# A change to a kernel

A Trainium2 kernel in Tile. Each change is traced through the code before it is run; then its result is given, and at the end why.

## The inputs

From the reference program:

~~~python
D_MODEL = 1024
BATCH = 1
SEQ = 512
DEPTH = 1
D_MIX = D_MODEL
HEAD_DIM = 64
N_Q_HEADS = 8
N_KV_HEADS = 2
Q_PER_KV = N_Q_HEADS // N_KV_HEADS
D_ATTN = N_Q_HEADS * HEAD_DIM
D_CONV = D_MIX - D_ATTN
CONV_WIDTH = 31
WINDOW = 128
BLOCK = 128
N_BUCKETS = 32
MAX_EXACT = N_BUCKETS // 2
MAX_DISTANCE = 128
D_FF = int(math.ceil(8 * D_MODEL / 3 / 256) * 256)
EPS = 1e-6
D_Q = N_Q_HEADS * HEAD_DIM
D_KV = N_KV_HEADS * HEAD_DIM
D_IN = D_Q + 2 * D_KV + 2 * D_CONV
A_GROUPS = 4
A_GROUP_DIM = 128
A_WIDTH = A_GROUPS * A_GROUP_DIM
CHUNK = 128
N_HEADS = 4
HEAD_DIM_2 = 128
B_WIDTH = N_HEADS * HEAD_DIM_2
KV_LATENT = 256
ROT_DIM = HEAD_DIM_2 // 4
IDX_HEADS = 4
IDX_DIM = 64
IDX_ROT = IDX_DIM // 4
TOPK_MAX = 256
Q_BLOCK = 128
ROPE_THETA = 500000.0
N_BRANCHES = 2
PEER_HEADS = 8
PEER_KEY_DIM = 256
PEER_HALF = PEER_KEY_DIM // 2
N_KEYS = 128
N_EXPERTS = N_KEYS * N_KEYS
PEER_TOPK = 16
PEER_BLOCK = 128
IN_WIDTH = sum(SPLITS)
_drawn_inputs = setup_inputs
def setup_inputs(seed=0):
    out = dict(first_inputs(seed))
    for name, value in second_inputs(seed + 1).items():
        if name != "x":
            out[name + "_2"] = value
    return out
def setup_inputs(seed=0):
    import zlib
    import numpy as np
    out = dict(_drawn_inputs(seed))
    spreads = {}
    factors = {'conv_ln_b': 3.159,
     'attn_sinks': 7.174,
     'norm1_g_2': 5.615,
     'v_norm_g_2': 25.198,
     'v_norm_b_2': 24.584,
     'spatial_b_2': 2.785,
     'kv_norm_g_2': 8.0,
     'q_norm_g_2': 8.0,
     'k_norm_g_2': 8.0,
     'norm2_g_2': 56.396}
    for name, (base, spread) in spreads.items():
        noise = np.random.default_rng([zlib.crc32(name.encode()), seed]).standard_normal(out[name].shape)
        drawn = base * np.exp(spread * noise) if base else spread * noise
        out[name] = __import__('jax').numpy.asarray(drawn.astype(out[name].dtype))
    for name, factor in factors.items():
        out[name] = (out[name] * factor).astype(out[name].dtype)
    return out
~~~

## The kernel

This version passes the check below. Parts that the changes do not touch are left out, as marked.

~~~python
import math
from contextlib import ExitStack
import numpy as np
import concourse.bass as bass
import concourse.tile as tile
from concourse import mybir
from concourse._compat import with_exitstack
F32 = mybir.dt.float32
F32R = mybir.dt.float32r
F16 = mybir.dt.float16
BF16 = mybir.dt.bfloat16
I32 = mybir.dt.int32
U32 = mybir.dt.uint32
AF = mybir.ActivationFunctionType
OP = mybir.AluOpType
AX = mybir.AxisListType
PSUM = bass.MemoryType.PSUM
DRAM = bass.MemoryType.DRAM
EPS = 1e-6
NEG = -1.0e30
GBUFS = 4
R_US = 2.1
TOP_US = 4.0
G1_US = 0.9
G_US = 2.4
NSPILL = 100
N_PE_TAPS = (0, 0, 0, 8)
N_GATE = 5
SA_BUFS = 4
CONV_US = 4.4
ATT_US = 2.0
ATT2_US = 1.0
TOPK_US = 3.2
ATT3_US = 4.0
N_HEAD = 3
N_RES = 2
N_U = 320
SPAIR = [N_HEAD + i for i in range(64 - N_HEAD) if i * NSPILL // 2 // (64 - N_HEAD) != (i + 1) * NSPILL // 2 // (64 - N_HEAD)]
SPILL = [2 * p + j for p in SPAIR for j in range(2)]
MAGIC = 1.5 * 2.0 ** 23
def _two_pi():
    c1 = 6.28125
    c2 = math.floor((2 * math.pi - c1) * 2.0 ** 19) / 2.0 ** 19
    return c1, c2, float(np.float32(2 * math.pi - c1 - c2))
TWO_PI = _two_pi()
PI_LO = float(np.nextafter(np.float32(math.pi), np.float32(0)))
@with_exitstack
def tile_layers(ctx: ExitStack, tc: tile.TileContext, A: dict, out: bass.AP):
    nc = tc.nc
    V, S, T, G = nc.vector, nc.scalar, nc.tensor, nc.gpsimd
    def pool(name, bufs=1, stack=ctx, **kw):
        return stack.enter_context(tc.tile_pool(name=name, bufs=bufs, **kw))
    consts = pool("consts")
    keep = pool("keep")
    ring = pool("ring")
    small = pool("small", bufs=4)
    ps = pool("ps", bufs=4, space=PSUM)
    def bank(tag):
        return ps.tile([128, 512], F32, tag=tag, name="bank_" + tag)
    h = [keep.tile([128, 1024], F32, name=f"h{tb}") for tb in range(4)]
    nc.sync.dma_start(h[0], A["x"][0, 0:128, :])
    cst = consts.tile([128, CST_W], F32)
    nc.sync.dma_start(h[1], A["x"][0, 128:256, :])
    ident = cst[:, C_ID:C_ID + 128]
    neghalf = consts.tile([128, 16], F32)
    G.memset(neghalf, -0.5)
    ones = consts.tile([128, 128], F32)
    G.memset(ones, 1.0)
    oneD = consts.tile([128, 128], F32)
    G.memset(oneD, 1.0 / 512)
    gvec = A["gvec"]
    def bcast_row(pl, src, off, n, name):
        t = pl.tile([128, n], F32, name=name)
        nc.scalar.dma_start(t, bass.AP(tensor=src.tensor, offset=src.offset + off, ap=[[0, 128], [1, n]]))
        return t
    cos = consts.tile([128, 4, 48], F32, name="cos")
    sin = consts.tile([128, 4, 48], F32, name="sin")
    def rope_tables():
        with ExitStack() as st:
            wk = pool("rope", stack=st)
            pi32 = wk.tile([128, 4], I32, name="pi32")
            nc.gpsimd.dma_start(pi32, A["positions_2"].rearrange("o (b p) -> p (o b)", p=128), allow_slow_non_contiguous=True)
            pf = wk.tile([128, 4], F32, name="pf")
            V.tensor_copy(pf, pi32)
            ang = wk.tile([128, 4, 48], F32, name="ang")
            inv = cst[:, C_INV:C_INV + 48]
            V.tensor_tensor(ang, pf[:, :, None].to_broadcast([128, 4, 48]), inv[:, None, :].to_broadcast([128, 4, 48]), op=OP.mult)
            nr = wk.tile([128, 4, 48], F32, name="nr")
# ... lines 89 to 97 left out
    pace = [None]
    lead = [None]
    normed = [None]
    turned = [None]
    def order(ins):
        return tc.issue_after(ins) if ins is not None else ExitStack()
    def unit(src, n=1024, after=(None, None)):
        raw = ring.tile([128, 1024], F32, tag="raw", name="raw", bufs=4)
        nc.sync.dma_start(raw[:, :n], src[:, :n])
        hi = ring.tile([128, 1024], F32R, tag="whi", name="whi", bufs=4)
        lo = ring.tile([128, 1024], F32R, tag="wlo", name="wlo", bufs=4)
        with order(after[0]):
            lead[0] = S.copy(hi[:, :n], raw[:, :n]).ins
        with order(after[1]):
            pace[0] = V.tensor_tensor(lo[:, :n], raw[:, :n], hi[:, :n].bitcast(F32), op=OP.subtract).ins
        return hi, lo
    wt = A["wt"]
    wpos = [0]
    def next_unit(n=1024, after=(None, None)):
        u = unit(wt[wpos[0]], n, after)
        wpos[0] += 1
        return u
    def split(hi, lo, src):
        a = S.copy(hi, src).ins
        return a, V.tensor_tensor(lo, src, hi.bitcast(F32), op=OP.subtract).ins
    def mm3(o, lh, ll, rh, rl, start, stop):
        T.matmul(o, lh, rh, start=start, stop=False)
        T.matmul(o, lh, rl, start=False, stop=False)
        T.matmul(o, ll, rh, start=False, stop=stop)
    def rsqrt(ssq, scale, shape, after=None):
        r = small.tile(shape, F32, name="rstd", tag=f"rstd{shape[1]}")
        with order(after):
            V.tensor_scalar(r, ssq, scale, EPS, op0=OP.mult, op1=OP.add)
        G.tensor_tensor(r, r, neghalf[:, :shape[1]], op=OP.pow)
        return r
    def norm(wk, src, g_b, xs=None, after=(None, None)):
        ssq = small.tile([128, 1], F32, name="ssq")
        if xs is None:
            xs = wk.tile([128, 1024], F32, name="xs", tag="xs", bufs=2)
        with order(after[0]):
            S.activation(xs, src, AF.Square, accum_out=ssq)
        r = rsqrt(ssq, 1.0 / 1024, [128, 1], after[1])
        normed[0] = V.scalar_tensor_tensor(xs, src, r, g_b, op0=OP.mult, op1=OP.mult).ins
        return xs
    def to_T(xs, hi, lo, tb):
        for hf in range(2):
            pt = bank("b")
            for k in range(4):
                T.transpose(pt[:, k * 128:(k + 1) * 128], xs[:, (hf * 4 + k) * 128:(hf * 4 + k + 1) * 128], ident)
            turned[0] = split(hi[:, tb, hf * 4:hf * 4 + 4, :], lo[:, tb, hf * 4:hf * 4 + 4, :],
                              pt.rearrange("p (k t) -> p k t", k=4))
    def proj_T(u, xhi, xlo, nk=8, c0=0, o=None):
        o = bank("a") if o is None else o
        for k in range(nk):
            mm3(o, u[0][:, c0 + k * 128:c0 + (k + 1) * 128], u[1][:, c0 + k * 128:c0 + (k + 1) * 128],
                xhi[:, :, k, :], xlo[:, :, k, :], k == 0, k == nk - 1)
        return o
    def proj_tok(os, chi, clo, tbs, ntot, start_k, us, kper, ncol):
        for j, u in enumerate(us):
            for tb in tbs:
                for kk in range(kper):
                    k = start_k + j * kper + kk
                    if k >= ntot:
                        continue
                    mm3(os[tb][:, :ncol], chi(tb, k), clo(tb, k), u[0][:, kk * ncol:(kk + 1) * ncol],
                        u[1][:, kk * ncol:(kk + 1) * ncol], k == 0, k == ntot - 1)
    def proj_first(xhi, xlo, res, after=lambda i: (None, None), n=4):
        us = []
        for hf in range(2):
            for i in range(n):
                if hf == 0:
                    us.append(next_unit(after=after(i)))
                    res.append(bank("a"))
                for k in range(8):
                    mm3(res[i][:, hf * 256:(hf + 1) * 256], us[i][0][:, k * 128:(k + 1) * 128], us[i][1][:, k * 128:(k + 1) * 128],
                        xhi[:, 2 * hf:2 * hf + 2, k, :], xlo[:, 2 * hf:2 * hf + 2, k, :], k == 0, k == 7)
            yield 0.0
    def chain(*gs):
        for g_ in gs:
            yield from g_
    def zipped(*gs):
        gs = list(gs)
        while gs:
            for g_ in list(gs):
                t = next(g_, None)
                if t is None:
                    gs.remove(g_)
                else:
                    yield t
    def advance(gen, us):
        while us > 0:
            c = next(gen, None)
            if c is None:
                return 0.0
            if c == 0.0:
                return 0.0
            us -= c
        return us
    def transition(wk, src, nk, gp, gn, xhi, xlo, first, after=None, pre=None):
        hi, lo = src
# ... lines 198 to 200 left out
        ssq = [small.tile([128, 2], F32, name=f"ssqo{tb}", bufs=2) for tb in range(4)]
        def sumsq(o, tb, hf):
            S.activation(xhi[:, tb, 4 * hf:4 * hf + 4, :], o.rearrange("p (k t) -> p k t", k=4), AF.Square,
                         accum_out=ssq[tb][:, hf:hf + 1])
# ... lines 205 to 207 left out
        for tb in range(4):
# ... lines 209 to 217 left out
        for tb in range(4):
# ... lines 219 to 221 left out
            if gp is not None:
                sumsq(os1[tb], tb, 1)
                s1 = small.tile([128, 1], F32, name="ssq1")
                V.tensor_tensor(s1, ssq[tb][:, 0:1], ssq[tb][:, 1:2], op=OP.add)
                r = rsqrt(s1, 1.0 / 1024, [128, 1])
                xs = wk.tile([128, 1024], F32, name="xs", tag="xs", bufs=2)
# ... lines 228 to 241 left out
    cathi = pc.tile([128, 4, 8, 128], F32R, name="cathi")
    catlo = pc.tile([128, 4, 8, 128], F32R, name="catlo")
    stx = ExitStack()
    px1 = pool("x1", stack=stx)
    xhi = px1.tile([128, 4, 8, 128], F32R, name="xhi")
    xlo = px1.tile([128, 4, 8, 128], F32R, name="xlo")
    with ExitStack() as st:
# ... lines 249 to 251 left out
        S.activation(small.tile([128, 1], F32, name="warm"), neghalf[:, 0:1], AF.Square)
        pr = []
        first = proj_first(xhi, xlo, pr, lambda i: turned[0] if i else (None, normed[0]), 2)
        for tb in range(4):
# ... lines 256 to 262 left out
    with ExitStack() as st:
        pa = pool("b1a", stack=st)
        wk = pool("b1wk", stack=st)
        cw = pa.tile([128, 4, 34], F32, name="cw")
# ... lines 267 to 269 left out
        acc = [pa.tile([128, 512], F32, name=f"acc{c}") for c in range(4)]
        def conv(c, a_ps, g_ps):
            sg = wk.tile([128, 512], F32, name="sg", bufs=2)
            S.activation(sg, g_ps, AF.Tanh, scale=0.5)
            hc = wk.tile([128, 542], F32, name="hc", bufs=3)
# ... lines 275 to 278 left out
            if npe:
                cp = bank("b")
                last = pace[0]
                for j in range(npe):
                    dg = wk.tile([128, 128], F32, name="dg", bufs=3)
# ... lines 284 to 287 left out
            def taps():
                if not npe:
                    S.activation(ac, hc[:, 30:542], AF.Identity, bias=cw[:, c, 31:32], scale=cw[:, c, 30:31])
                for j in range(npe, 31 if npe else 30):
                    V.scalar_tensor_tensor(ac, hc[:, j:j + 512], cw[:, c, j:j + 1], ac, op0=OP.mult, op1=OP.add)
                    yield 0.7
# ... lines 294 to 302 left out
        cst1 = pt_.tile([128, 384], F32, name="cst1")
        nc.gpsimd.dma_start(cst1, A["cst1"])
        sink = pa.tile([128, 8], F32, name="sink")
        nc.gpsimd.dma_start(sink, bass.AP(tensor=A["attn_sinks"].tensor, offset=A["attn_sinks"].offset, ap=[[0, 128], [1, 8]]))
        rb = pt_.tile([32, 8], F32, name="rb")
        nc.gpsimd.dma_start(rb, A["rel_bias"])
        oh = pt_.tile([32, 383], F32, name="oh")
# ... lines 310 to 312 left out
        bsb = pt_.tile([8, 383], F32, name="bsb")
        S.copy(bsb, bps[:8, :383])
        dpool = pool("b1d", stack=st, space=DRAM)
        bdr = dpool.tile([8, 383], F32, name="bdr")
        nc.gpsimd.dma_start(bdr, bsb)
        bias = pa.tile([128, 8, 256], F32, name="bias")
# ... lines 319 to 321 left out
        for j in range(4):
            rev = pt_.tile([128, 2, 256], F32, name="rev", bufs=2)
# ... lines 324 to 330 left out
        qT = pa.tile([128, 4, 512], F32, name="qT")
        kT = pa.tile([128, 512], F32, name="kT")
        vT = pa.tile([128, 512], F32, name="vT")
# ... lines 334 to 340 left out
        vt = pa.tile([128, 4, 128], F32, name="vt")
        S.copy(vt, vps.rearrange("p (b d) -> p b d", b=4))
        def att1(b):
            k0 = 0 if b else 128
            sas = [at.tile([128, 4, 256], F32, name="sa", bufs=SA_BUFS) for _ in range(2)]
# ... lines 346 to 357 left out
            for n in range(2):
                sa, sk = sas[n], sink[:, n * 4:n * 4 + 4]
                m = small.tile([128, 4], F32, name="m")
                V.tensor_reduce(m, sa[:, :, k0:], axis=AX.X, op=OP.max)
                V.tensor_tensor(m, m, sk, op=OP.max)
                nm = small.tile([128, 4], F32, name="nm")
                V.tensor_scalar(nm, m, -1.0, None, op0=OP.mult)
                es = small.tile([128, 4], F32, name="es")
                V.tensor_tensor(es, sk, m, op=OP.subtract)
                S.activation(es, es, AF.Exp)
                den = small.tile([128, 4], F32, name="den")
# ... lines 369 to 377 left out
                for kb in kbs:
# ... lines 379 to 381 left out
                    pT = at.tile([128, 512], F32, name="pT", bufs=2)
# ... lines 383 to 388 left out
        av = chain(zipped(att1(0), att1(1)), zipped(att1(2), att1(3)))
# ... lines 390 to 414 left out
        for c in range(4):
            V.tensor_tensor(acc[c], acc[c], mu, op=OP.subtract)
            sq = wk.tile([128, 512], F32, name="sg", bufs=2)
# ... lines 418 to 420 left out
        v4 = small.tile([128, 4], F32, name="v4")
        V.tensor_reduce(v4, var[:, 0:16].rearrange("p (c b) -> p b c", c=4), axis=AX.X, op=OP.add)
        r4 = rsqrt(v4, 1.0, [128, 4])
        S.activation(small.tile([128, 1], F32, name="warm"), r4[:, 0:1], AF.Silu)
        rdg = wk.tile([128, 4, 128], F32, name="rdg")
        for tb in range(4):
# ... lines 427 to 430 left out
        for c in range(4):
            V.tensor_tensor(acc[c], acc[c], rs, op=OP.mult)
            sl = wk.tile([128, 512], F32, name="sg", bufs=2)
# ... lines 434 to 443 left out
    xhi = px2.tile([128, 4, 8, 128], F32R, name="xhi")
    xlo = px2.tile([128, 4, 8, 128], F32R, name="xlo")
# ... lines 446 to 448 left out
        transition(wk, src1, 8, 1, 2, xhi, xlo, proj_first(xhi, xlo, pr), pre=(os0, 2))
# ... lines 450 to 452 left out
    hdhi = pc.tile([128, 22, 512], F32R, name="hdhi")
    hdlo = pc.tile([128, 22, 512], F32R, name="hdlo")
    with ExitStack() as st:
        wk = pool("ffs", stack=st)
        for f in range(22):
# ... lines 458 to 462 left out
            sg = wk.tile([128, 512], F32, name="sg", bufs=2)
# ... lines 464 to 471 left out
    xhi = px3.tile([128, 4, 8, 128], F32R, name="xhi")
    xlo = px3.tile([128, 4, 8, 128], F32R, name="xlo")
# ... lines 474 to 476 left out
    def index_proj():
        us = [next_unit(870 if j < 2 else 580) for j in range(3)]
        for tb in range(4):
            ios.append(bank("a"))
            proj_tok(ios, chi, clo, [tb], 8, 0, us, 3, 290)
            if tb == 2:
                yield
        yield
# ... lines 485 to 491 left out
    yahi = b2.tile([128, 4, 4, 128], F32R, name="yahi")
    yalo = b2.tile([128, 4, 4, 128], F32R, name="yalo")
    qT2 = b2.tile([128, 4, 512], F32, name="qT2")
    kT2 = b2.tile([128, 512], F32, name="kT2")
    vv = b2.tile([128, 4, 128], F32, name="vv")
    masks = [cst[:, C_CAUS:C_CAUS + 128]] + [b2.tile([128, (b + 1) * 128], F32, name=f"mask{b}") for b in range(1, 4)]
    gts = b2.tile([128, 2 * N_GATE, 512], F32, name="gts")
# ... lines 499 to 502 left out
    idx = [pi.tile([128, 580], F32, name=f"idx{tb}") for tb in range(4)]
    kvg = bcast_row(pi, A["gsm"], 0, 256, "kvg")
    qkg = bcast_row(pi, A["gsm"], 256, 256, "qkg")
    def rope(x, tb, off, half, nh):
        r = 2 * half
        cb = cos[:, tb, off:off + r][:, None, :].to_broadcast([128, nh, r])
        sb = sin[:, tb, off:off + r][:, None, :].to_broadcast([128, nh, r])
        tc_ = wk.tile([128, nh, r], F32, name="rc", tag="rc")
        ts_ = wk.tile([128, nh, r], F32, name="rs", tag="rs")
        V.tensor_tensor(tc_, x[:, :, 0:r], cb, op=OP.mult)
        V.tensor_tensor(ts_, x[:, :, 0:r], sb, op=OP.mult)
        V.tensor_tensor(x[:, :, 0:half], tc_[:, :, 0:half], ts_[:, :, half:r], op=OP.subtract)
        V.tensor_tensor(x[:, :, half:r], tc_[:, :, half:r], ts_[:, :, 0:half], op=OP.add)
    qiT = pi.tile([128, 2, 512], F32, name="qiT")
    kiT = pi.tile([128, 512], F32, name="kiT")
    wi = pi.tile([128, 4, 4], F32, name="wi")
    def index_block(tb):
        x5 = idx[tb][:, 256:576].rearrange("p (n d) -> p n d", n=5)
        rope(x5, tb, 32, 8, 5)
        kk = wk.tile([128, 2, 64], F32, name="kk")
# ... lines 523 to 533 left out
        for h2 in range(2):
# ... lines 535 to 538 left out
            for hh in range(2):
                rl = wk.tile([128, 512], F32, name="rl", bufs=2)
# ... lines 541 to 548 left out
    for tb in range(4):
        S.copy(idx[tb][:, 0:290], ios[tb][:, :290])
    us = [next_unit(870 if j < 2 else 580) for j in range(3)]
    for tb in range(4):
# ... lines 553 to 556 left out
    def topk(b):
        sc = masks[b]
        for r_ in range(16):
            m8 = small.tile([128, 8], F32, name="m8")
            V.max(out=m8, in_=sc)
            V.match_replace(out=sc, in_to_replace=m8, in_values=sc, imm_value=-3.3e38)
            yield 2 * (60 + 128 * (b + 1)) / 960
        V.tensor_scalar(sc, sc, -3.2e38, NEG, op0=OP.is_gt, op1=OP.mult)
        yield 0.4
    def att2s():
        for b in range(4):
            yield from att2(b)
    tk = chain(topk(1), topk(2), topk(3), att2s())
    d = 0.0
    cnhi = pi.tile([128, 4, 2, 128], F32R, name="cnhi")
    cnlo = pi.tile([128, 4, 2, 128], F32R, name="cnlo")
    ukv = next_unit(512)
    for tb in range(4):
        ckv = idx[tb][:, 0:256]
        cn = wk.tile([128, 256], F32, name="cn")
        s1 = small.tile([128, 1], F32, name="ssq1")
        S.activation(cn, ckv, AF.Square, accum_out=s1)
        r = rsqrt(s1, 1.0 / 256, [128, 1])
        V.scalar_tensor_tensor(cn, ckv, r, kvg, op0=OP.mult, op1=OP.mult)
# ... lines 581 to 589 left out
    for tb in range(4):
# ... lines 591 to 595 left out
        qk = wk.tile([128, 5, 128], F32, name="qk", bufs=2)
        s5 = small.tile([128, 5], F32, name="s5")
# ... lines 598 to 606 left out
        S.activation(uTs[tb], proj_T(next_unit(), xhi, xlo, o=bank("b")), AF.Gelu_apprx_tanh)
# ... lines 608 to 619 left out
    ybhi = pat.tile([128, 4, 4, 128], F32R, name="ybhi")
    yblo = pat.tile([128, 4, 4, 128], F32R, name="yblo")
    sta = ExitStack()
    wa = pool("b2aw", stack=sta, side="right")
    def att2(b):
        n = (b + 1) * 128
        sa = wa.tile([128, 4, 512], F32, name="sa", bufs=1)
# ... lines 627 to 631 left out
        nm = small.tile([128, 4], F32, name="nm4")
        V.tensor_reduce(nm, sa[:, :, :n], axis=AX.X, op=OP.max)
        V.tensor_scalar(nm, nm, -1.0, None, op0=OP.mult)
        den = small.tile([128, 4], F32, name="den4")
# ... lines 636 to 643 left out
        for kb in range(b + 1):
# ... lines 645 to 647 left out
            pT = wa.tile([128, 512], F32, name="pT", bufs=2)
# ... lines 649 to 656 left out
    wsT = wk.tile([128, 4, 128], F32, name="wsT")
# ... lines 658 to 661 left out
    bs = wk.tile([1, 512], F32, name="bs")
# ... lines 663 to 668 left out
    for tb in range(4):
        gv = wk.tile([128, 512], F32, name=f"gv{tb}")
        S.activation(gv, vbk[tb], AF.Gelu_apprx_tanh)
        bst = small.tile([128, 6], F32, name="bst")
        V.bn_stats(bst, gv)
        mv = small.tile([128, 2], F32, name="mv")
# ... lines 675 to 677 left out
        V.tensor_tensor(gv, gv, vg, op=OP.mult)
        V.tensor_tensor(gv, gv, vb, op=OP.add)
        vn.append(gv)
    def gate(dst):
        S.activation(dst, proj_T(next_unit(), xhi, xlo), AF.Tanh, scale=0.5)
# ... lines 683 to 689 left out
        for tb in range(4):
# ... lines 691 to 693 left out
        V.tensor_tensor(uT, uT, zb, op=OP.mult)
# ... lines 695 to 706 left out
    with ExitStack() as st:
        wk = pool("b2m", stack=st)
        mgr = [wk.tile([128, 512], F32, name=f"mg{m}") for m in range(8)]
        for m in range(8):
            if m < N_GATE:
                t1, t2 = gts[:, 2 * m, :], gts[:, 2 * m + 1, :]
            else:
                t1, t2 = [wk.tile([128, 512], F32, name=f"gx{j}", bufs=2) for j in range(2)]
# ... lines 715 to 730 left out
    xhi8 = px.tile([128, 8, 512], F32R, name="xhi")
    xlo8 = px.tile([128, 8, 512], F32R, name="xlo")
    xhi = xhi8.rearrange("p k (b t) -> p b k t", b=4)
    xlo = xlo8.rearrange("p k (b t) -> p b k t", b=4)
    hn3 = h[0]
    hn2 = h[1]
    gidx2 = px.tile([128, 64], I32, name="gidx2")
    ga2 = px.tile([128, 64], F32, name="ga2")
    gidx = px.tile([128, 128], I32, name="gidx")
    ggate = px.tile([128, 128], F32, name="ggate")
    ga = px.tile([128, 128], F32, name="ga")
    pg = pool("pg", side="right")
    gres = []
    drp = pool("peerd", space=DRAM)
    h_dram = drp.tile([3, 128, 1024], F32, name="h_dram")
    g_dram = drp.tile([16 - N_RES, 128, 24, 8, 16], F32, name="g_dram")
    a_dram = drp.tile([32, 128, 4, N_U], F32, name="a_dram")
    def xs4(tb):
        if tb < 3:
            nc.scalar.dma_start(h_dram[tb], h[tb])
        return (None, None, hn2, hn3)[tb]
    pr4 = []
    with ExitStack() as st:
        wk = pool("tr3", stack=st)
        transition(wk, (lambda tb, k: mghi[:, tb, k, :], lambda tb, k: mglo[:, tb, k, :]), 8, None, 5, xhi, xlo,
                   proj_first(xhi, xlo, pr4), xs4)
    stx.close()
    nc.scalar.dma_start(hn2[0:64], hn2[64:128])
    def u_block(i1, ap, tag):
        u = unit(A["ut"][i1])
        o = bank(tag)[:, :N_U]
        for k in range(8):
            mm3(o, u[0][:, k * 128:(k + 1) * 128], u[1][:, k * 128:(k + 1) * 128],
                xhi8[:, k, 0:N_U], xlo8[:, k, 0:N_U], k == 0, k == 7)
        S.activation(ap, o, AF.Gelu_apprx_tanh)
    def gather(table, idx, k):
        r = pg.tile([128, 1024], F32, name="rows", bufs=GBUFS)
        G.indirect_dma_start(out=r, out_offset=None, in_=table,
                             in_offset=bass.IndirectOffsetOnAxis(ap=idx[:, k:k + 1], axis=0))
        return r
    def gathered():
        for k in range(64):
            r = gather(A["peer_u"], gidx2, k)
            with tc.issue_after(pace[0]):
                V.scalar_tensor_tensor(r, r, 1.0, hn2, op0=OP.mult, op1=OP.mult, accum_out=ga2[:, k:k + 1])
            yield 1.2
        made2.append(True)
        while len(ready) < 2:
            yield 0.0
        for k in range(128):
            r = gather(A["peer_u"], gidx, k)
            with tc.issue_after(pace[0]):
                V.scalar_tensor_tensor(r, r, 1.0, hn3, op0=OP.mult, op1=OP.mult, accum_out=ga[:, k:k + 1])
            yield 1.2
        S.activation(ga, ga, AF.Gelu_apprx_tanh)
        V.tensor_tensor(ga, ga, ggate, op=OP.mult)
        for k in range(128):
            r = gather(A["peer_v"], gidx, k)
            with tc.issue_after(pace[0]):
                V.scalar_tensor_tensor(h[3], r, ga[:, k:k + 1], h[3], op0=OP.mult, op1=OP.add)
            yield 1.2
    def top_keys(sub, tb, hps):
        sv, si = tops[tb]
        for hp in hps:
            x = sub[:, hp, :]
            with order(pace[0]):
                V.max(out=sv[:, hp, 0:8], in_=x)
                V.max_index(out=si[:, hp, 0:8], in_max=sv[:, hp, 0:8], in_values=x)
                V.match_replace(out=x, in_to_replace=sv[:, hp, 0:8], in_values=x, imm_value=-3.0e38)
                V.max(out=sv[:, hp, 8:16], in_=x)
                V.max_index(out=si[:, hp, 8:16], in_max=sv[:, hp, 8:16], in_values=x)
            yield 1.0
    def keys(pr, tb):
        sv, si = tops[tb]
        sf = pr.tile([128, 8, 2, 16], F16, name="sf")
        V.tensor_copy(sf, si.rearrange("p (h a) k -> p h a k", a=2))
        s4 = sv.rearrange("p (h a) k -> p h a k", a=2)
        bv = pr.tile([128, 8, 16], F32, name="bv")
        bp = pr.tile([128, 8, 16], U32, name="bp")
# ... lines 810 to 815 left out
        for j in range(8):
# ... lines 817 to 824 left out
            yield 1.1
        ki_ = pr.tile([128, 2, 128], U32, name="ki_")
        kf = pr.tile([128, 2, 128], F16, name="kf")
        bpf = bp.rearrange("p h k -> p (h k)")
        sl = pr.tile([128, 2, 128], F32, name="slot")
# ... lines 830 to 840 left out
        for a in range(2):
            for b0 in range(0, 16, 8):
                sx = pr.tile([128, 4, 128, 2], F16, name="ohh", bufs=2).rearrange("p x i t -> p (x i t)")
                S.copy(sx.rearrange("p (b h k) -> p b h k", b=8, h=8),
                       sf[:, :, a, b0:b0 + 8].rearrange("p h b -> p b h")[:, :, :, None].to_broadcast([128, 8, 8, 16]))
                eq = pr.tile([128, 4, 128, 2], F16, name="ohl", bufs=2).rearrange("p x i t -> p (x i t)")
# ... lines 847 to 854 left out
                yield 1.2
        if tb == 2:
            S.copy(sl, pt2[:, 0:256].rearrange("p (a s) -> p a s", a=2))
            for p0 in (0, 64):
                s0 = 64 - p0
# ... lines 860 to 862 left out
        ge = pr.tile([128, 8, 16], F32, name="ge")
        V.tensor_tensor(ge, bv, bv[:, :, 0:1].to_broadcast([128, 8, 16]), op=OP.subtract)
        S.activation(ge, ge, AF.Exp)
        gsu = small.tile([128, 8], F32, name="gsu")
        V.tensor_reduce(gsu, ge, axis=AX.X, op=OP.add)
# ... lines 868 to 883 left out
        if tb == 2:
            S.activation(gT2, pt[:, 320:384], AF.Copy, scale=2.0 ** -14)
        yield 2.0
    def weights2():
        S.activation(zg[64:128, 0:64], ga2[64:128], AF.Gelu_apprx_tanh)
        S.activation(zg[0:64, 64:128], ga2[0:64], AF.Gelu_apprx_tanh)
        zp = bank("b")[:, 0:64]
        T.matmul(zp, zg, fold, start=True, stop=True)
        V.tensor_tensor(gT2, zp, gT2, op=OP.mult)
        for j in range(3):
            V.tensor_copy(w2s[:, j], gT2)
            if j < 2:
                V.tensor_tensor(gT2, gT2, w2s[:, j], op=OP.subtract)
    def build(pr, tb):
        sT = sTs[tb]
        for ts in range(8):
            gt = pr.tile([128, 128, 16], F32, name="gt", bufs=2)
            for t8 in range(0, 16, 8):
                made = tb == 2 and ts >= 4
                part = lambda x, t: x[:, t:t + 8].rearrange("p (g q) -> p g q", g=4)[:, :, None, :].to_broadcast([128, 4, 128, 2])
                t0 = ts * 16 + t8
                oh1 = pr.tile([128, 4, 128, 2], F16, name="oh1", bufs=2)
                oh2 = pr.tile([128, 4, 128, 2], F16, name="oh2", bufs=1)
                io = iota16[:, None].to_broadcast([128, 4, 128, 2])
                V.tensor_tensor(oh1, io, part(sT[:, 0], t0), op=OP.is_equal)
                V.tensor_tensor(oh2, io, part(sT[:, 1], t0), op=OP.is_equal)
                ohs = []
                for name in ("ohh", "ohl", "ohm")[:3 if made else 2]:
                    o_ = pr.tile([128, 4, 128, 2], F16, name=name, bufs=1 if name == "ohm" else 2)
                    o_ = o_.bitcast(BF16) if made else o_[:]
                    x_ = part(w2s[:, len(ohs)], t0 - 64) if made else part(sT[:, 2 + len(ohs)], t0)
                    V.tensor_tensor(o_, oh2, x_, op=OP.mult)
                    ohs.append(o_)
                for q in range(2):
                    gp = bank("b").rearrange("p (t i) -> p t i", t=4)
                    for j in range(4):
                        g2, t2 = 2 * q + j // 2, j % 2
                        for o_ in ohs:
                            T.matmul(gp[:, j, :], o_[:, g2, :, t2], oh1[:, g2, :, t2], start=o_ is ohs[0], stop=o_ is ohs[-1])
                    S.activation(gt[:, :, t8 + 4 * q:t8 + 4 * q + 4].rearrange("p i t -> p t i"), gp, AF.Copy,
                                 scale=1.0 if made else 2.0 ** -14)
                yield 2.4
            for g in range(N_RES):
                S.copy(gres[g][:, tb * 8 + ts], gt[:, 8 * g:8 * g + 8, :])
            nc.scalar.dma_start(g_dram[:, :, tb * 8 + ts].rearrange("g p i t -> p g (i t)"),
                                gt[:, 8 * N_RES:, :].rearrange("p (g i) t -> p g (i t)", i=8))
    gat = gathered()
    ready, made2 = [], []
    with ExitStack() as st:
        ptop = pool("ptop", stack=st)
        sTs = {tb: ptop.tile([128, 4, 128], F16, name=f"sT{tb}") for tb in (0, 2)}
        sTs[1] = sTs[0]
        gT2 = ptop.tile([128, 64], F32, name="gT2")
        w2s = ptop.tile([128, 3, 64], BF16, name="w2s")
        zg = ptop.tile([128, 128], F32, name="zg")
        G.memset(zg, 0.0)
        fold = ptop.tile([128, 64], F32, name="fold")
        V.tensor_tensor(fold, ident[:, 0:64], ident[:, 64:128], op=OP.add)
        turn16 = ptop.tile([128, 128], F16, name="turn16")
        V.tensor_copy(turn16.rearrange("p (a t) -> p a t", a=2), ident[:, None, 64:128].to_broadcast([128, 2, 64]))
        tops = [(ptop.tile([128, 16, 16], F32, name=f"sv{tb}"), ptop.tile([128, 16, 16], U32, name=f"si{tb}")) for tb in range(4)]
        iota16 = ptop.tile([128, 128, 2], F16, name="iota16")
        V.tensor_copy(iota16, cst[:, C_IOTA:C_IOTA + 128][:, :, None].to_broadcast([128, 128, 2]))
        iotab = ptop.tile([128, 16, 128], F16, name="iotab")
        V.tensor_copy(iotab, cst[:, C_IOTA:C_IOTA + 16][:, :, None].to_broadcast([128, 16, 128]))
        ident16 = ptop.tile([128, 128], F16, name="ident16")
        V.tensor_copy(ident16, ident)
        st2 = ExitStack()
        pk = pool("pk", stack=st2)
        sub = [pk.tile([128, 16, 128], F32, name=f"sub{tb}") for tb in range(4)]
        skT = pk.tile([128, 16, 128], F32, name="skT")
        nc.scalar.dma_start(skT, A["skT"])
        todo = []
        def routed():
            while todo or not keyed:
                if todo:
                    yield from todo.pop(0)
                else:
                    yield 0.0
            st2.close()
            pres = pool("pres", side="right")
            gres.extend(pres.tile([128, 24, 8, 16], F32, name=f"gres{g}") for g in range(N_RES))
            pr = pool("pr", stack=st)
            yield from keys(pr, 2)
            yield from keys(pr, 3)
            for tb in (0, 1):
                yield from keys(pr, tb)
                yield from build(pr, tb)
            while not made2:
                next(gat)
            weights2()
# ... lines 975 to 977 left out
        route = routed()
        d1 = d2 = 0.0
        for c4 in range(4):
            sb_ = [bank("b") for _ in range(4)]
            for j in range(4):
                hp = c4 * 4 + j
                qc = pk.tile([128, 512], F32, name="qc", bufs=2)
                S.copy(qc, pr4[j] if c4 == 0 else proj_T(next_unit(), xhi, xlo))
                for tb in range(4):
                    T.matmul(sb_[tb][:, j * 128:(j + 1) * 128], qc[:, tb * 128:(tb + 1) * 128], skT[:, hp, :],
                             start=True, stop=True)
                if c4:
                    d1 = advance(route, d1 + TOP_US)
            for tb in range(4):
                S.copy(sub[tb][:, c4 * 4:c4 * 4 + 4, :], sb_[tb].rearrange("p (a n) -> p a n", a=4))
            todo += [top_keys(sub[tb], tb, range(c4 * 4, c4 * 4 + 4)) for tb in (2, 3, 0, 1)]
        keyed.append(True)
        for n4 in range(0, len(SPILL), 4):
            ab = ptop.tile([128, 4, N_U], F32, name="ab", bufs=2)
            for j in range(4):
                u_block(SPILL[n4 + j], ab[:, j, :], "a")
                d1 = advance(route, d1 + R_US)
                if ready:
                    d2 = advance(gat, d2 + G1_US)
            nc.scalar.dma_start(a_dram[n4 // 4], ab)
        for _ in route:
            pass
    with ExitStack() as st:
        pv = pool("pv", stack=st)
        yb_ = [[bank("a") for _ in range(2)] for _ in range(2)] + [[bank("b") for _ in range(2)]]
        state = {"debt": 0.0}
        def first(p, j):
            if j == 0:
                if p in SPAIR:
                    n = SPAIR.index(p)
                    if n % 2 == 0:
                        state["al"] = pv.tile([128, 4, N_U], F32, name="al", bufs=2)
                        nc.sync.dma_start(state["al"], a_dram[n // 2])
                    state[p] = state["al"][:, 2 * (n % 2):2 * (n % 2) + 2, :]
                else:
                    state[p] = pv.tile([128, 2, N_U], F32, name="av", bufs=2)
            if p not in SPAIR:
                u_block(2 * p + j, state[p][:, j, :], "b")
        def second(p):
            i1 = 2 * p
            if i1 % 8 == 0 and i1 // 8 < N_RES:
                state["gl"] = gres[i1 // 8]
            elif i1 % 8 == 0:
                state["gl"] = pv.tile([128, 24, 8, 16], F32, name="gl", bufs=2)
                nc.sync.dma_start(state["gl"], g_dram[i1 // 8 - N_RES])
            av = state.pop(p)
            g4 = state["gl"][:, :, i1 % 8:i1 % 8 + 2, :]
            V.tensor_tensor(g4[:, 0:N_U // 16], av.rearrange("p b (s t) -> p s b t", t=16), g4[:, 0:N_U // 16], op=OP.mult)
            whi = pv.tile([128, 2, 384], F32R, name="wvhi", bufs=3)
            wlo = pv.tile([128, 2, 384], F32R, name="wvlo", bufs=3)
            split(whi.rearrange("p b (s t) -> p s b t", t=16), wlo.rearrange("p b (s t) -> p s b t", t=16), g4)
            return whi, wlo
        def v_block(i1, w):
            vu = unit(A["peer_v"][i1 * 128:(i1 + 1) * 128, :])
            for tb in range(3):
                for hf in range(2):
                    mm3(yb_[tb][hf], w[0][:, i1 % 2, tb * 128:(tb + 1) * 128], w[1][:, i1 % 2, tb * 128:(tb + 1) * 128],
                        vu[0][:, hf * 512:(hf + 1) * 512], vu[1][:, hf * 512:(hf + 1) * 512], i1 == 0, i1 == 127)
        for j in range(2):
            first(0, j)
        w = second(0)
        first(1, 0)
        for p in range(64):
            if p < 63:
                first(p + 1, 1)
                wn = second(p + 1)
            v_block(2 * p, w)
            state["debt"] = advance(gat, state["debt"] + G_US)
            if p < 62:
                first(p + 2, 0)
            v_block(2 * p + 1, w)
            state["debt"] = advance(gat, state["debt"] + G_US)
            w = wn
        for _ in gat:
            pass
        nc.sync.dma_start(out[0, 384:512, :], h[3])
        for tb in range(3):
            nc.sync.dma_start(h[tb], h_dram[tb])
        for tb in range(3):
# ... lines 1062 to 1065 left out
C_ID, C_CAUS, C_INV, C_IOTA = 0, 128, 256, 304
CST_W = 432
def _bucket(d):
    if d < 16:
        return d
    big = 16 + int(np.float32(np.log(np.float32(d) / np.float32(16))) / np.float32(math.log(8.0)) * np.float32(16))
    return min(big, 31)
# ... lines 1073 to 1088 left out
def _chunk(m, cols):
    w = m[:, cols]
    k = w.shape[0] // 128
    w = w.reshape(k, 128, -1).transpose(1, 0, 2).reshape(128, -1)
    u = np.zeros((128, 1024), np.float32)
    u[:, :w.shape[1]] = w
    return u
def _pack(I):
    I = {k: np.asarray(v) for k, v in I.items()}
    A, U = {}, []
# ... lines 1099 to 1101 left out
    def ag(c):
        U.append(_chunk(w, ar(768 + c * 128, 896 + c * 128)))
        U.append(_chunk(w, ar(1280 + c * 128, 1408 + c * 128)))
# ... lines 1105 to 1118 left out
    def tok(w, ncol, kper):
        for n in range(w.shape[1] // ncol):
            for k in range(0, w.shape[0] // 128, kper):
                U.append(_chunk(w[k * 128:(k + kper) * 128], ar(n * ncol, (n + 1) * ncol)))
# ... lines 1123 to 1135 left out
    def gate(m):
        for j in range(2):
            U.append(_chunk(w, 2116 + j * 1024 + ar(m * 128, m * 128 + 128)))
# ... lines 1139 to 1165 left out
def kernel(**inputs):
    import concourse.bacc as _bacc
    from concourse.bass_utils import run_bass_kernel_spmd as _run
    arrays = _pack(inputs)
    nc = _bacc.Bacc("TRN2", target_bir_lowering=False, num_devices=1)
    aps = {n: nc.dram_tensor(f"in_{n}_dram", a.shape, mybir.dt.from_np(a.dtype), kind="ExternalInput").ap()
           for n, a in arrays.items()}
    out = nc.dram_tensor("out_0_dram", (1, 512, 1024), F32, kind="ExternalOutput").ap()
    with tile.TileContext(nc) as tc:
        tile_layers(tc, aps, out)
    r = _run(nc, [{f"in_{n}_dram": a for n, a in arrays.items()}], core_ids=[0])
    return r.results[0]["out_0_dram"]
~~~

## The check

Each version is built for the chip and then run in the instruction-level simulator with its race detector on. The run must end, and the outputs must be finite and agree with the reference within bounds. A version can fail by a data race, a semaphore race, a deadlock, NaN or inf, wrong values, a read of memory that it has not written, or a refusal by the build. The simulator fills memory that was never written with NaN and refuses most reads of bytes that still belong to an earlier tile. Tile gives a tile its slot at its first write; tiles of one tag take their slots in the order in which the code first writes them, while other ready work may be reordered; a deadlock over slots is found when the kernel is built.

## Change 1, to the kernel above

~~~diff
--- before.py
+++ after.py
@@ -19,11 +19,11 @@
 EPS = 1e-6
 NEG = -1.0e30
 GBUFS = 4
-R_US = 2.1
-TOP_US = 4.0
-G1_US = 0.9
-G_US = 2.4
-NSPILL = 100
+TOP_US = 5.0
+R_US = 4.6
+G_US = 5.4
+GATHER = 1.0
+NSPILL = 112
 N_PE_TAPS = (0, 0, 0, 8)
 N_GATE = 5
 SA_BUFS = 4
@@ -33,10 +33,10 @@
 TOPK_US = 3.2
 ATT3_US = 4.0
 N_HEAD = 3
-N_RES = 2
+N_RES = 3
+DMA_SCRATCH = 4096
 N_U = 320
 SPAIR = [N_HEAD + i for i in range(64 - N_HEAD) if i * NSPILL // 2 // (64 - N_HEAD) != (i + 1) * NSPILL // 2 // (64 - N_HEAD)]
-SPILL = [2 * p + j for p in SPAIR for j in range(2)]
 MAGIC = 1.5 * 2.0 ** 23
 def _two_pi():
     c1 = 6.28125
@@ -52,8 +52,9 @@
         return stack.enter_context(tc.tile_pool(name=name, bufs=bufs, **kw))
     consts = pool("consts")
     keep = pool("keep")
-    ring = pool("ring")
     small = pool("small", bufs=4)
+    str_ = ExitStack()
+    ring = pool("ring", stack=str_)
     ps = pool("ps", bufs=4, space=PSUM)
     def bank(tag):
         return ps.tile([128, 512], F32, tag=tag, name="bank_" + tag)
@@ -740,7 +741,8 @@
     ggate = px.tile([128, 128], F32, name="ggate")
     ga = px.tile([128, 128], F32, name="ga")
     pg = pool("pg", side="right")
-    gres = []
+    pres = pool("pres", side="right")
+    gres = [pres.tile([128, 24, 8, 16], F32, name=f"gres{g}") for g in range(N_RES)]
     drp = pool("peerd", space=DRAM)
     h_dram = drp.tile([3, 128, 1024], F32, name="h_dram")
     g_dram = drp.tile([16 - N_RES, 128, 24, 8, 16], F32, name="g_dram")
@@ -756,13 +758,24 @@
                    proj_first(xhi, xlo, pr4), xs4)
     stx.close()
     nc.scalar.dma_start(hn2[0:64], hn2[64:128])
-    def u_block(i1, ap, tag):
-        u = unit(A["ut"][i1])
-        o = bank(tag)[:, :N_U]
-        for k in range(8):
-            mm3(o, u[0][:, k * 128:(k + 1) * 128], u[1][:, k * 128:(k + 1) * 128],
-                xhi8[:, k, 0:N_U], xlo8[:, k, 0:N_U], k == 0, k == 7)
-        S.activation(ap, o, AF.Gelu_apprx_tanh)
+    str_.close()
+    ring2 = pool("ring2")
+    def pair_unit(src):
+        raw = ring2.tile([128, 2, 1024], F32, tag="raw", name="raw", bufs=2)
+        nc.sync.dma_start(raw, src)
+        hi = ring2.tile([128, 2, 1024], F32R, tag="whi", name="whi", bufs=2)
+        lo = ring2.tile([128, 2, 1024], F32R, tag="wlo", name="wlo", bufs=2)
+        lead[0] = S.copy(hi, raw).ins
+        pace[0] = V.tensor_tensor(lo, raw, hi.bitcast(F32), op=OP.subtract).ins
+        return hi, lo
+    def u_pair(p, ap, tag):
+        u = pair_unit(A["ut"][2 * p:2 * p + 2].rearrange("b p c -> p b c"))
+        for j in range(2):
+            o = bank(tag)[:, :N_U]
+            for k in range(8):
+                mm3(o, u[0][:, j, k * 128:(k + 1) * 128], u[1][:, j, k * 128:(k + 1) * 128],
+                    xhi8[:, k, 0:N_U], xlo8[:, k, 0:N_U], k == 0, k == 7)
+            S.activation(ap[:, j, :], o, AF.Gelu_apprx_tanh)
     def gather(table, idx, k):
         r = pg.tile([128, 1024], F32, name="rows", bufs=GBUFS)
         G.indirect_dma_start(out=r, out_offset=None, in_=table,
@@ -773,7 +786,7 @@
             r = gather(A["peer_u"], gidx2, k)
             with tc.issue_after(pace[0]):
                 V.scalar_tensor_tensor(r, r, 1.0, hn2, op0=OP.mult, op1=OP.mult, accum_out=ga2[:, k:k + 1])
-            yield 1.2
+            yield 1.3
         made2.append(True)
         while len(ready) < 2:
             yield 0.0
@@ -781,14 +794,14 @@
             r = gather(A["peer_u"], gidx, k)
             with tc.issue_after(pace[0]):
                 V.scalar_tensor_tensor(r, r, 1.0, hn3, op0=OP.mult, op1=OP.mult, accum_out=ga[:, k:k + 1])
-            yield 1.2
+            yield 1.3
         S.activation(ga, ga, AF.Gelu_apprx_tanh)
         V.tensor_tensor(ga, ga, ggate, op=OP.mult)
         for k in range(128):
             r = gather(A["peer_v"], gidx, k)
             with tc.issue_after(pace[0]):
                 V.scalar_tensor_tensor(h[3], r, ga[:, k:k + 1], h[3], op0=OP.mult, op1=OP.add)
-            yield 1.2
+            yield 1.3
     def top_keys(sub, tb, hps):
         sv, si = tops[tb]
         for hp in hps:
@@ -799,7 +812,7 @@
                 V.match_replace(out=x, in_to_replace=sv[:, hp, 0:8], in_values=x, imm_value=-3.0e38)
                 V.max(out=sv[:, hp, 8:16], in_=x)
                 V.max_index(out=si[:, hp, 8:16], in_max=sv[:, hp, 8:16], in_values=x)
-            yield 1.0
+            yield 1.6
     def keys(pr, tb):
         sv, si = tops[tb]
         sf = pr.tile([128, 8, 2, 16], F16, name="sf")
@@ -822,7 +835,7 @@
             o8 = bv[:, j, 8:16]
             V.max(out=o8, in_=x)
             V.max_index(out=bp[:, j, 8:16], in_max=o8, in_values=x)
-            yield 1.1
+            yield 1.4
         ki_ = pr.tile([128, 2, 128], U32, name="ki_")
         kf = pr.tile([128, 2, 128], F16, name="kf")
         bpf = bp.rearrange("p h k -> p (h k)")
@@ -852,7 +865,7 @@
                     T.matmul(pt[:, a * 128:(a + 1) * 128], l, r, start=(b0 + b == 0), stop=(b0 + b == 15))
                     if tb == 2:
                         T.matmul(pt2[:, a * 128:(a + 1) * 128], turn16, e3[:, b], start=(b0 + b == 0), stop=(b0 + b == 15))
-                yield 1.2
+                yield 1.4
         if tb == 2:
             S.copy(sl, pt2[:, 0:256].rearrange("p (a s) -> p a s", a=2))
             for p0 in (0, 64):
@@ -883,7 +896,7 @@
         S.copy(sTs[tb], pt.rearrange("p (a t) -> p a t", a=4))
         if tb == 2:
             S.activation(gT2, pt[:, 320:384], AF.Copy, scale=2.0 ** -14)
-        yield 2.0
+        yield 3.0
     def weights2():
         S.activation(zg[64:128, 0:64], ga2[64:128], AF.Gelu_apprx_tanh)
         S.activation(zg[0:64, 64:128], ga2[0:64], AF.Gelu_apprx_tanh)
@@ -915,14 +928,14 @@
                     V.tensor_tensor(o_, oh2, x_, op=OP.mult)
                     ohs.append(o_)
                 for q in range(2):
-                    gp = bank("b").rearrange("p (t i) -> p t i", t=4)
+                    gp = bank("b").rearrange("p (i t) -> p i t", t=4)
                     for j in range(4):
                         g2, t2 = 2 * q + j // 2, j % 2
                         for o_ in ohs:
-                            T.matmul(gp[:, j, :], o_[:, g2, :, t2], oh1[:, g2, :, t2], start=o_ is ohs[0], stop=o_ is ohs[-1])
-                    S.activation(gt[:, :, t8 + 4 * q:t8 + 4 * q + 4].rearrange("p i t -> p t i"), gp, AF.Copy,
+                            T.matmul(gp[:, :, j], o_[:, g2, :, t2], oh1[:, g2, :, t2], start=o_ is ohs[0], stop=o_ is ohs[-1])
+                    S.activation(gt[:, :, t8 + 4 * q:t8 + 4 * q + 4], gp, AF.Copy,
                                  scale=1.0 if made else 2.0 ** -14)
-                yield 2.4
+                yield 3.4 if made else 2.7
             for g in range(N_RES):
                 S.copy(gres[g][:, tb * 8 + ts], gt[:, 8 * g:8 * g + 8, :])
             nc.scalar.dma_start(g_dram[:, :, tb * 8 + ts].rearrange("g p i t -> p g (i t)"),
@@ -950,7 +963,8 @@
         V.tensor_copy(ident16, ident)
         st2 = ExitStack()
         pk = pool("pk", stack=st2)
-        sub = [pk.tile([128, 16, 128], F32, name=f"sub{tb}") for tb in range(4)]
+        sub = [gres[tb].rearrange("p s i t -> p (s i t)")[:, 0:2048].rearrange("p (a n) -> p a n", a=16) if tb < 2 else
+               pk.tile([128, 16, 128], F32, name=f"sub{tb}") for tb in range(4)]
         skT = pk.tile([128, 16, 128], F32, name="skT")
         nc.scalar.dma_start(skT, A["skT"])
         todo = []
@@ -961,11 +975,11 @@
                 else:
                     yield 0.0
             st2.close()
-            pres = pool("pres", side="right")
-            gres.extend(pres.tile([128, 24, 8, 16], F32, name=f"gres{g}") for g in range(N_RES))
             pr = pool("pr", stack=st)
             yield from keys(pr, 2)
             yield from keys(pr, 3)
+            for tb in (0, 1):
+                yield from top_keys(sub[tb], tb, range(16))
             for tb in (0, 1):
                 yield from keys(pr, tb)
                 yield from build(pr, tb)
@@ -982,7 +996,10 @@
             for j in range(4):
                 hp = c4 * 4 + j
                 qc = pk.tile([128, 512], F32, name="qc", bufs=2)
-                S.copy(qc, pr4[j] if c4 == 0 else proj_T(next_unit(), xhi, xlo))
+                if c4 and j % 2 == 0:
+                    uq = pair_unit(wt[wpos[0]:wpos[0] + 2].rearrange("b p c -> p b c"))
+                    wpos[0] += 2
+                S.copy(qc, pr4[j] if c4 == 0 else proj_T((uq[0][:, j % 2], uq[1][:, j % 2]), xhi, xlo))
                 for tb in range(4):
                     T.matmul(sb_[tb][:, j * 128:(j + 1) * 128], qc[:, tb * 128:(tb + 1) * 128], skT[:, hp, :],
                              start=True, stop=True)
@@ -990,34 +1007,33 @@
                     d1 = advance(route, d1 + TOP_US)
             for tb in range(4):
                 S.copy(sub[tb][:, c4 * 4:c4 * 4 + 4, :], sb_[tb].rearrange("p (a n) -> p a n", a=4))
-            todo += [top_keys(sub[tb], tb, range(c4 * 4, c4 * 4 + 4)) for tb in (2, 3, 0, 1)]
+            todo += [top_keys(sub[tb], tb, range(c4 * 4, c4 * 4 + 4)) for tb in (2, 3)]
         keyed.append(True)
-        for n4 in range(0, len(SPILL), 4):
+        for n2 in range(0, len(SPAIR), 2):
             ab = ptop.tile([128, 4, N_U], F32, name="ab", bufs=2)
-            for j in range(4):
-                u_block(SPILL[n4 + j], ab[:, j, :], "a")
-                d1 = advance(route, d1 + R_US)
+            for j in range(2):
+                u_pair(SPAIR[n2 + j], ab[:, 2 * j:2 * j + 2, :], "a")
                 if ready:
-                    d2 = advance(gat, d2 + G1_US)
-            nc.scalar.dma_start(a_dram[n4 // 4], ab)
+                    g1 = GATHER * (2 - len(made2))
+                    d2 = advance(gat, d2 + g1)
+                d1 = advance(route, d1 + R_US - (g1 if ready else 0.0))
+            nc.scalar.dma_start(a_dram[n2 // 2], ab)
         for _ in route:
             pass
     with ExitStack() as st:
         pv = pool("pv", stack=st)
         yb_ = [[bank("a") for _ in range(2)] for _ in range(2)] + [[bank("b") for _ in range(2)]]
         state = {"debt": 0.0}
-        def first(p, j):
-            if j == 0:
-                if p in SPAIR:
-                    n = SPAIR.index(p)
-                    if n % 2 == 0:
-                        state["al"] = pv.tile([128, 4, N_U], F32, name="al", bufs=2)
-                        nc.sync.dma_start(state["al"], a_dram[n // 2])
-                    state[p] = state["al"][:, 2 * (n % 2):2 * (n % 2) + 2, :]
-                else:
-                    state[p] = pv.tile([128, 2, N_U], F32, name="av", bufs=2)
-            if p not in SPAIR:
-                u_block(2 * p + j, state[p][:, j, :], "b")
+        def first(p):
+            if p in SPAIR:
+                n = SPAIR.index(p)
+                if n % 2 == 0:
+                    state["al"] = pv.tile([128, 4, N_U], F32, name="al", bufs=2)
+                    nc.sync.dma_start(state["al"], a_dram[n // 2])
+                state[p] = state["al"][:, 2 * (n % 2):2 * (n % 2) + 2, :]
+            else:
+                state[p] = pv.tile([128, 2, N_U], F32, name="av", bufs=2)
+                u_pair(p, state[p], "b")
         def second(p):
             i1 = 2 * p
             if i1 % 8 == 0 and i1 // 8 < N_RES:
@@ -1032,26 +1048,22 @@
             wlo = pv.tile([128, 2, 384], F32R, name="wvlo", bufs=3)
             split(whi.rearrange("p b (s t) -> p s b t", t=16), wlo.rearrange("p b (s t) -> p s b t", t=16), g4)
             return whi, wlo
-        def v_block(i1, w):
-            vu = unit(A["peer_v"][i1 * 128:(i1 + 1) * 128, :])
-            for tb in range(3):
-                for hf in range(2):
-                    mm3(yb_[tb][hf], w[0][:, i1 % 2, tb * 128:(tb + 1) * 128], w[1][:, i1 % 2, tb * 128:(tb + 1) * 128],
-                        vu[0][:, hf * 512:(hf + 1) * 512], vu[1][:, hf * 512:(hf + 1) * 512], i1 == 0, i1 == 127)
-        for j in range(2):
-            first(0, j)
+        def v_pair(p, w):
+            vu = pair_unit(A["peer_v"][p * 256:(p + 1) * 256, :].rearrange("(b p) c -> p b c", b=2))
+            for j in range(2):
+                for tb in range(3):
+                    for hf in range(2):
+                        mm3(yb_[tb][hf], w[0][:, j, tb * 128:(tb + 1) * 128], w[1][:, j, tb * 128:(tb + 1) * 128],
+                            vu[0][:, j, hf * 512:(hf + 1) * 512], vu[1][:, j, hf * 512:(hf + 1) * 512],
+                            p == 0 and j == 0, p == 63 and j == 1)
+        first(0)
         w = second(0)
-        first(1, 0)
         for p in range(64):
             if p < 63:
-                first(p + 1, 1)
+                first(p + 1)
                 wn = second(p + 1)
-            v_block(2 * p, w)
-            state["debt"] = advance(gat, state["debt"] + G_US)
-            if p < 62:
-                first(p + 2, 0)
-            v_block(2 * p + 1, w)
-            state["debt"] = advance(gat, state["debt"] + G_US)
+            v_pair(p, w)
+            state["debt"] = advance(gat, state["debt"] + G_US + (0.0 if p in SPAIR else G_US / 2))
             w = wn
         for _ in gat:
             pass
@@ -1167,7 +1179,7 @@
     import concourse.bacc as _bacc
     from concourse.bass_utils import run_bass_kernel_spmd as _run
     arrays = _pack(inputs)
-    nc = _bacc.Bacc("TRN2", target_bir_lowering=False, num_devices=1)
+    nc = _bacc.Bacc("TRN2", target_bir_lowering=False, num_devices=1, dynamic_dma_scratch_size=DMA_SCRATCH)
     aps = {n: nc.dram_tensor(f"in_{n}_dram", a.shape, mybir.dt.from_np(a.dtype), kind="ExternalInput").ap()
            for n, a in arrays.items()}
     out = nc.dram_tensor("out_0_dram", (1, 512, 1024), F32, kind="ExternalOutput").ap()
~~~

### Trace

1. The diff in order.
- Constants: pacing numbers change, `NSPILL` 100→112, `N_RES` 2→3, `DMA_SCRATCH = 4096` is new, `SPILL` and `G1_US` go.
- `ring` is opened after `small`, on its own stack `str_`.
- `pres`/`gres` are opened before the last transition, three tiles instead of two.
- `str_.close()`, then `ring2` with tags `raw`, `whi`, `wlo`, bufs=2, each [128,2,1024]; `u_pair` replaces `u_block`.
- Yield costs change.
- `build`: the PSUM layout of `gp` goes from (t i) to (i t).
- `sub[0]`, `sub[1]` become views of `gres[0]`, `gres[1]`; `routed` runs their `top_keys` late.
- Query projection, spill loop and final loop work on pairs.
- Bacc gets a smaller dynamic DMA scratch.

2. Is `unit()` called after its pool is closed? `ring` closes after `transition(..., xs4)`, whose generator `proj_first(xhi, xlo, pr4)` made four `next_unit` calls. Afterwards the `qc` line uses `pr4[j]` for c4 = 0 and `uq` otherwise; spill and final loops call `u_pair` and `v_pair`. No printed call of `unit` remains. `pace[0]` still names the last ring instruction, which is only an ordering target.

3. Weight positions. c4 = 1, j = 0 loads `wt[wpos:wpos+2]` and adds 2; j = 1 takes index 1 of the same tile; j = 2 loads the next pair. The three c4 trips use 6 pairs = 12 units, the old count of `next_unit()` calls. `uq[0][:, j % 2]` is [128,1024], and `proj_T` slices columns k*128 of it. Both halves are written by the pair's copy and subtract before any matmul.

4. Can closing `ring` upset pools above it? `ring2` needs 3 tags × 2 × 8192 = 49152 B; `ring` had 3 × 4 × 4096 = 49152 B. `stx.close()` comes just before `str_.close()`, and `small` was moved beneath `ring`, which fits `ring` being on top of its side at that point. The opening line of `px` is left out, so its side cannot be confirmed here.

5. Space in the routing phase, against the old version. `gres` grows by one tile, 24·8·16·4 = 12288 B. The scratch shrinks 16384→4096, giving back 12288 B, since the Trainium skill puts the SWDGE descriptor carveout at 16 KiB per partition. With `pr` open the slack is therefore unchanged. With `pk` open: consts about 4.3 KiB, keep 16, small about 3, ring2 48, px about 34, pg 16, pres 36, ptop about 27, and pk 16 + 8 + 4 = 28. That is about 212 KiB of 220. The final phase also gains and gives back one 12288 B tile.

6. Space during the last transition, where `pres` is new: 4.3 + 16 + 3 + 48 + 34 + 16 + 36, plus mghi/mglo 32 and the transition's own rows and xs, about 12, is near 202 KiB of 220. Whether `stx` holds anything besides the merged tiles is in left-out lines, so this is the least certain total.

7. Does the smaller scratch starve a gpsimd DMA? The gathers move 128 rows of 4 KiB, one index per partition. The Trainium skill's hang page names too many descriptors for the carveout as a hang cause, but the counts here are small: 128 rows per gather, 512 elements for the positions. No printed gpsimd transfer is large in descriptors.

8. `sub` aliasing. `gres[0]` has 3072 floats per partition; columns 0:2048 are slots s = 0..15. Writers in order: `S.copy(sub[tb][:, c4*4:c4*4+4, :], ...)` fills all 16 rows over four c4 trips. Readers: `top_keys(sub[tb], tb, range(16))` for tb 0 and 1. The next writer is `S.copy(gres[g][:, tb * 8 + ts], ...)` in `build(pr, 0)`. Could build(0) overwrite sub[1] before its top keys are read? The `for tb in (0, 1): yield from top_keys` loop finishes before the loop holding keys/build starts, and both names reach one tile, so Tile orders the WAR. `st2.close()` frees only sub[2], sub[3], skT and qc, after `todo` has drained. The printed part of `keys` reads `tops[tb]`, all written by then. Build later fills slots 0..7, 8..15 and, in left-out lines, presumably 16..23.

9. `build` in PSUM. `gp[:, :, j]` writes 128 fp32 at step 4 inside one bank. Does the start at j = 1 harm j = 0? The skill's PSUM page says `first_mm` clears bits, not data, and the j = 0 group is complete before j = 1 starts. Columns 4i+j are disjoint. The activation reads [128,128,4] contiguously into `gt[:, :, t8+4q:+4]`, the same shape. The page warns that a non-contiguous pattern slows the matmul, which is speed only. fp32 output stays legal.

10. N_RES = 3: `gt[:, 24:, :]` gives 104/8 = 13 groups, `g_dram` has 16 − 3 = 13. `second` uses `gres` for i1 = 0, 8, 16 and loads `g_dram[0]` at i1 = 24, last `g_dram[12]` at 120.

11. Spill. `i*56//61` steps 56 times over i = 0..60, so SPAIR has 56 entries; n2 = 0,2,...,54 writes `a_dram[0..27]` of 32. `ab[:, 2j:2j+2, :]` is indexed by j in `u_pair`. Readback: n even loads `a_dram[n // 2]`, n odd takes the upper half of the same tile. The pairing matches.
Is `g1` ever unbound? The argument `g1 if ready else 0.0` is evaluated before `advance(route, ...)` runs, hence with the same `ready` as the preceding `if`.
If the gather generator has passed `made2` while `ready` has one entry, it yields 0.0 and `advance` returns. No endless loop.

12. Final loop. first(0), second(0); p = 0: first(1), second(1), v_pair(0); p = 62: first(63), second(63), v_pair(62); p = 63: v_pair(63) with w = wn. Rows p*256..p*256+255 as `(b p) c` put block 2p+j at index j, matching `w[0][:, j, ...]`. Start holds only at p = 0, j = 0 and stop only at p = 63, j = 1; each yb_ bank holds one group.

13. Slots: could bufs=2 lock? v_pair(p)'s `lo` waits for the unit two back, at worst v_pair(p−1) or u_pair(p), whose matmuls need w(p−1) or xhi8 and xlo8, all emitted earlier. Tag b: four banks, two kept by yb_, u_pair uses one at a time and its Gelu frees it. `al`, `av`, wvhi (3) are consumed pair by pair. The gather's ordering edge points backward to an already emitted `pace[0]`.

14. During c4 trips `sb_` holds all four b banks; does the route ask for one? Until `keyed` is filled it only runs `top_keys`, which uses no bank.

15. Forecast: a pass is expected. The riskiest new access is sub[0]/sub[1] inside `gres`, closed by the `top_keys(sub[tb], tb, range(16))` loop before any `build`. The remaining risk is a build refusal over space or pool order near the last transition.

Verdict before the run: it passes the check (chance of passing: 77 in 100).

### Result

The version passed the check.

## Why change 1 passed

A near version produced NaN or inf:

~~~text
NonfiniteError: gres1_6486 has 3923 nonfinite elements, 3.9906819661458335%
~~~

From that version to this one:

~~~diff
--- before.py
+++ after.py
@@ -981,4 +981,5 @@
             for tb in (0, 1):
                 yield from top_keys(sub[tb], tb, range(16))
+            for tb in (0, 1):
                 yield from keys(pr, tb)
                 yield from build(pr, tb)
~~~

The likeliest place to break was `sub[0]` and `sub[1]`, now views of `gres[0]` and `gres[1]`. `build(pr, 0)` writes slots 0..7 of every resident tile through `S.copy(gres[g][:, tb * 8 + ts], ...)`. In `gres[1]` these are columns 0..1023, which are rows 0..7 of `sub[1]`. The separate loop `yield from top_keys(sub[tb], tb, range(16))` finishes both tiles before any build, and Tile keeps that order on the shared tile.

In the near version one loop held all three calls. `build(pr, 0)` therefore replaced half of the scores in `sub[1]` with gate weights. `top_keys(sub[1], ...)` then ranked those weights, and its `match_replace` wrote -3.0e38 into them. `build(pr, 1)` rewrites only slots 8..15, so slots 0..7 keep the fill. In `second`, `g4` is multiplied by the activations, and -3.0e38 times a value above about 1.13 overflows (likely).

The message names `gres1`. 3923 at 3.9907 % means 98304 elements, which is 128 × 24·2·16, the size of one `g4`. The rule, that a view's reads must precede the other user's writes in program order, comes from the code. The message shows the breach.

The trace in hindsight. The forecast was right. Step 8 decided it: it asked "Could build(0) overwrite sub[1] before its top keys are read?" and closed this with the separate loop that the near version lacks. Recounted: 56 entries in `SPAIR`, `a_dram[0..27]`, 13 groups in `g_dram`, 12 units in 6 pairs. Step 6 rested on left-out lines, step 4 on the unseen opening of `px`, step 8 on the unseen third build, and step 7 on an estimate of descriptors. The pass settles the doubts over space, pool order and the 4096 scratch for build and simulator only; behaviour on a chip was not run.

To carry over. When scratch data is placed in a view of a buffer that later holds results, list which slots each loop trip writes in all such buffers, and check that every view has been read for the last time before the first trip that writes any of them.
